# A change to a kernel

A Trainium2 kernel in raw Bass. Each change is traced through the code before it is run; then its result is given, and at the end why.

## The inputs

From the reference program:

~~~python
D_MODEL = 1024
BATCH = 1
SEQ = 256
DEPTH = 2
CHUNK = 64
POOL_WIDTH = D_MODEL // 2
POOL_WINDOWS = (2, 4, 8, 16)
N_POOL_GROUPS = len(POOL_WINDOWS)
POOL_GROUP = POOL_WIDTH // N_POOL_GROUPS
SB_WIDTH = D_MODEL - POOL_WIDTH
SB_HEAD_DIM = 64
SB_HEADS = SB_WIDTH // SB_HEAD_DIM
Q_BLOCK = 128
IN_WIDTH = POOL_WIDTH + 3 * SB_WIDTH
D_FF = 2816
N_EXPERTS = 8
TOP_K = 2
EXPERT_FF = 2816
MOE_BLOCK = 256
N_DENSE = (DEPTH + 1) // 2
N_MOE = DEPTH // 2
DN_ALPHA = (2 * DEPTH) ** 0.25
DN_BETA = (8 * DEPTH) ** -0.25
LN_EPS = 1e-5
HG_HEADS = 4
HG_KDIM = 128
HG_VDIM = 128
HG_CHUNK = 64
ATT_GROUPS = ((128, 1), (512, 4), (2048, 16))
N_GROUPS = 3
ATT_HEADS = 4
ATT_DIM = 128
ROPE_THETA = 500000.0
ROPE_DIM = ATT_DIM // 4
D_FF_2 = 4 * D_MODEL
EPS = 1e-6
HG_QK_W = HG_HEADS * HG_KDIM
HG_V_W = HG_HEADS * HG_VDIM
ATT_W = ATT_HEADS * ATT_DIM
ATT_QKV_W = 3 * N_GROUPS * ATT_W
SPLITS = (HG_QK_W, HG_QK_W, HG_V_W, HG_V_W, ATT_QKV_W, D_MODEL, D_MODEL)
def setup_inputs(seed=0):
    out = dict(first_inputs(seed))
    for name, value in second_inputs(seed + 1).items():
        if name != "x":
            out[name + "_2"] = value
    return out
def setup_inputs(seed=0):
    import zlib
    import numpy as np
    out = dict(_drawn_inputs(seed))
    spreads = {}
    factors = {'norm1_g_2': 5.761, 'hg_lower_bounds_2': 3.783, 'hg_norm_g_2': 7.642}
    for name, (base, spread) in spreads.items():
        noise = np.random.default_rng([zlib.crc32(name.encode()), seed]).standard_normal(out[name].shape)
        drawn = base * np.exp(spread * noise) if base else spread * noise
        out[name] = __import__('jax').numpy.asarray(drawn.astype(out[name].dtype))
    for name, factor in factors.items():
        out[name] = (out[name] * factor).astype(out[name].dtype)
    return out
~~~

## The kernel

This version passes the check below. Parts that the changes do not touch are left out, as marked.

~~~python
from contextlib import ExitStack, contextmanager
import numpy as np
import concourse.bass as bass
from concourse import mybir
F32 = mybir.dt.float32
F32R = mybir.dt.float32r
I8 = mybir.dt.int8
I32 = mybir.dt.int32
ALU = mybir.AluOpType
ACT = mybir.ActivationFunctionType
AX = mybir.AxisListType.X
P = 128
D = 1024
S = 256
TT = S // P
# ... lines 16 to 47 left out
LAYER_COLS = (2, 3, 0, 1, 4, 5, 6, 7) + tuple(range(8, 34))
# ... lines 49 to 52 left out
def shape_constants():
# ... lines 54 to 69 left out
    shared = {k: c[k] for k in ("ident", "ones")}
# ... lines 71 to 88 left out
    return shared, first, second, levels
# ... lines 90 to 137 left out
def mixer_loads(A, layer):
    w = A["w_in"][layer].rearrange("(k p) n -> p k n", p=P)
    return column_loads(w, [c for _, _, c in MIXER_COLS]) + row_loads(A["w_out"][layer], KT)
# ... lines 141 to 148 left out
    for layer in range(DEPTH):
# ... lines 150 to 189 left out
class Chip:
    def __init__(self, nc, A, const_at, ctx):
# ... lines 192 to 196 left out
        self.shared = self.sb("shared", A["const_shared"].shape[1])
# ... lines 198 to 204 left out
        self.banks = [ctx.enter_context(nc.psum_tensor(f"bank{i}", [P, 512], F32))[:, :] for i in range(8)]
        self.own_dve, self.own_act = Own(self.sem("own_dve")), Own(self.sem("own_act"))
# ... lines 207 to 218 left out
    def shared_const(self, name):
        at, n = self.const_at["shared"][name]
        return self.shared[:, at:at + n]
# ... lines 222 to 231 left out
        self.neg_ge, self.neg_ones, self.before = fc("neg_ge"), fc("neg_ones"), fc("before")
# ... lines 233 to 235 left out
    def area(self, name):
        with ExitStack() as stack:
            def take(what, n, a=None, b=None, dt=F32):
                v = stack.enter_context(self.nc.sbuf_tensor(f"{name}_{what}", [P, n], dt))[:, :]
# ... lines 240 to 243 left out
def sync_weights(k, st, upto):
    q = k.nc.sync
    while st.next_load <= min(upto, st.pieces - 1) // 2:
        i = st.next_load
        before = i - len(st.raw)
# ... lines 249 to 253 left out
        for lo, hi, src in load.parts:
            q.dma_start(raw[:, :, lo:hi], src).then_inc(st.landed[i % len(st.raw)], 16)
        st.next_load += 1
def scalar_casts(k, st, upto):
    q = k.nc.scalar
    while st.next_cast <= min(upto, st.pieces - 1):
        n = st.next_cast
        raw, high, _ = st.views(n)
        if n % 2 == 0:
            q.wait_ge(st.landed[n // 2 % len(st.raw)], st.landed_count(n // 2))
        if n >= len(st.high):
            q.wait_ge(st.used, n - len(st.high) + 1)
        q.copy(high, raw).then_inc(st.cast, 1)
        st.next_cast += 1
def vector_lows(k, st, upto):
    q = k.nc.vector
    while st.next_low <= min(upto, st.pieces - 1):
        n = st.next_low
        if not st.pool_makes[n]:
            raw, high, low = st.views(n)
            q.wait_ge(st.cast, n + 1)
            q.tensor_tensor(low, raw, high.bitcast(F32), ALU.subtract).then_inc(st.low_dve, 1)
        st.next_low += 1
def gpsimd_lows(k, st, upto):
    q = k.nc.gpsimd
    while st.next_pool_low <= min(upto, st.pieces - 1):
        n = st.next_pool_low
        if st.pool_makes[n]:
            raw, high, low = st.views(n)
            q.wait_ge(st.cast, n + 1)
            q.tensor_tensor(low, raw, high.bitcast(F32), ALU.subtract).then_inc(st.low_pool, 1)
        st.next_pool_low += 1
def tensor_piece(k, st):
    n = st.next_piece
    st.next_piece += 1
    k.nc.tensor.wait_ge(*st.low_made(n))
    return st.views(n)[1:]
def three(T, out, stationary, moving, start, stop):
    T.matmul(out, stationary[0], moving[0], start=start, stop=False, skip_group_check=True)
    T.matmul(out, stationary[0], moving[1], start=False, stop=False, skip_group_check=True)
    return T.matmul(out, stationary[1], moving[0], start=False, stop=stop, skip_group_check=True)
def product(k, piece, x, half, bank, rows):
    out = tile2(k.banks[bank])
    for j in range(2):
        for kk in range(KT // 2):
            i = half * (KT // 2) + kk
            mine = [v[:, i, j * P:(j + 1) * P] if rows else v[:, i, :] for v in x]
            w = [v[:, kk, :] if rows else v[:, kk, j * P:(j + 1) * P] for v in piece]
            mm = three(k.nc.tensor, out[:, j, :], mine if rows else w, w if rows else mine,
                       start=(i == 0 and j == 0), stop=(i == KT - 1))
    return mm
def row_product(k, piece, x, i, t, tiles, first_bank):
    for half in range(2):
        mm = three(k.nc.tensor, k.banks[first_bank + 2 * t + half], [v[:, i, t * P:(t + 1) * P] for v in x],
                   [v[:, 0, half * 512:(half + 1) * 512] for v in piece], start=(i == 0), stop=(i == tiles - 1))
    return mm
def tensor_tail(k, x, tiles, first_bank, ready):
    T = k.nc.tensor
    pieces = []
    for i in range(tiles - TAIL, tiles):
        pieces.append((i, tensor_piece(k, k.weights)))
        T.wait_ge(*ready(i))
    for i, piece in pieces:
        mm = row_product(k, piece, x, i, 0, tiles, first_bank)
# ... lines 318 to 333 stand in the diff
    for b in range(4):
        t, g = divmod(b, 2)
        q.wait_ge(k.sem("turned"), base + b + 1)
        q.copy(k.x[0][:, 4 * g:4 * g + 4, t * P:(t + 1) * P],
               k.banks[b].rearrange("p (k s) -> p k s", k=4)).then_inc(k.sem("x_high_made"), 1)
def vector_transposes(k):
    q = k.nc.vector
    base = 4 * k.transposed
    for b in range(4):
        t, g = divmod(b, 2)
        at = (slice(None), slice(4 * g, 4 * g + 4), slice(t * P, (t + 1) * P))
        q.wait_ge(k.sem("x_high_made"), base + b + 1)
        q.tensor_tensor(k.x[1][at], k.banks[b].rearrange("p (k s) -> p k s", k=4), k.x[0][at].bitcast(F32),
                        ALU.subtract).then_inc(k.sem("x_made"), 1)
def x_ready(k, half):
    return k.sem("x_made"), 4 * k.transposed + 3 + half
def scalar_root(k, src, dst):
    q = k.nc.scalar
    k.roots += 1
    q.wait_ge(k.sem("variance"), k.roots)
    q.activation(dst, src, ACT.Sqrt).then_inc(k.sem("root"), 1)
def scalar_root_ahead(k):
    k.nc.scalar.activation(k.stats[:, 56:57], k.shared_const("ones")[:, 0:1], ACT.Sqrt)
def vector_root(k, v, r):
    V, own = k.nc.vector, k.own_dve
    k.inverted += 1
    step = k.stats[:, 57:58]
    V.wait_ge(k.sem("root"), k.inverted)
    V.reciprocal(r, r).then_inc(own.sem, 1)
    V.wait_ge(own.sem, own.up())
    V.scalar_tensor_tensor(out=step, in0=r, scalar=v, in1=r, op0=ALU.mult, op1=ALU.mult).then_inc(own.sem, 1)
    V.wait_ge(own.sem, own.up())
    V.tensor_scalar(step, step, -0.5, 1.5, ALU.mult, ALU.add).then_inc(own.sem, 1)
    V.wait_ge(own.sem, own.up())
    V.tensor_tensor(r, r, step, ALU.mult).then_inc(own.sem, 1)
    V.wait_ge(own.sem, own.up())
def norm_columns(k, t):
    st = k.stats[:, 16 * t:16 * t + 12].rearrange("p (a b) -> p a b", a=2)
    mv = k.stats[:, 16 * t + 12:16 * t + 14]
    return st, mv, k.stats[:, 16 * t + 14:16 * t + 15], k.stats[:, 16 * t + 15:16 * t + 16]
def vector_layer_norm(k, t, gains_ready):
    V, own, h, gains = k.nc.vector, k.own_dve, k.h, k.gains
    st, mv, rstd, var = norm_columns(k, t)
    for i in range(2):
        V.bn_stats(st[:, i, :], h[:, t, i * 512:(i + 1) * 512]).then_inc(own.sem, 1)
        n = own.up()
    V.wait_ge(own.sem, n)
    V.bn_aggr(mv, st).then_inc(own.sem, 1)
    V.wait_ge(own.sem, own.up())
    V.tensor_scalar(var, mv[:, 1:2], LN_EPS, None, ALU.add).then_inc(k.sem("variance"), 1)
    V.wait_ge(*gains_ready)
    V.scalar_tensor_tensor(out=h[:, t, :], in0=h[:, t, :], scalar=mv[:, 0:1], in1=gains[:, 0, :],
                           op0=ALU.subtract, op1=ALU.mult).then_inc(own.sem, 1)
    own.up()
    vector_root(k, var, rstd)
    V.scalar_tensor_tensor(out=h[:, t, :], in0=h[:, t, :], scalar=rstd, in1=gains[:, 1, :],
                           op0=ALU.mult, op1=ALU.add).then_inc(k.sem("normed"), 1)
def scalar_layer_norm(k, t):
    _, _, rstd, var = norm_columns(k, t)
    scalar_root(k, var, rstd)
def vector_residual(k, first_bank, t, ready):
    V, own, h = k.nc.vector, k.own_dve, k.h
    V.wait_ge(*ready)
# ... lines 397 to 414 left out
def norm_ready(k, t):
    return k.sem("normed"), 2 * k.normed - 1 + t
def scalar_gains(k, g, b):
    k.nc.scalar.wait_ge(*norm_ready(k, 1))
# ... lines 419 to 536 left out
def gpsimd_pool(k, m, layer):
    G, own = k.nc.gpsimd, k.own_pool
    G.wait_ge(k.sem("projected"), 8 * layer + 2)
    src = m.uT
    for g, w_ in enumerate(POOL_WINDOWS):
        lag = w_ // 2
        dst = m.sums if g % 2 == 0 else m.lagged
        G.tensor_copy(dst[:, g:4, 0:lag], src[:, g:4, 0:lag]).then_inc(own.sem, 1)
        own.up()
        G.tensor_tensor(dst[:, g:4, lag:S], src[:, g:4, lag:S], src[:, g:4, 0:S - lag], ALU.add).then_inc(own.sem, 1)
        G.wait_ge(own.sem, own.up())
        src = dst
    for g in range(4):
        s_ = m.pooled(g)
        G.tensor_tensor(s_, s_, k.inv_count[:, g, :], ALU.mult).then_inc(own.sem, 1)
        G.wait_ge(own.sem, own.up())
        G.tensor_tensor(s_, s_, m.uT[:, g, :], ALU.subtract).then_inc(k.sem("pooled"), 1)
def tensor_pool(k, m, layer):
    T = k.nc.tensor
    for _ in range(3):
        yield
    T.wait_ge(k.sem("loaded_pool_w"), 16 * (layer + 1))
    for g in range(4):
        T.wait_ge(k.sem("pooled"), 4 * layer + g + 1)
        if g:
            T.wait_ge(k.sem("pool_scaled"), 4 * layer + g)
        T.matmul(k.banks[3][:, 0:256], m.pool_w[:, g, :], m.pooled(g), start=True, stop=True).then_inc(
            k.sem("pool_mapped"), 1)
        yield
        yield
def scalar_pool(k, m, layer):
    A_ = k.nc.scalar
    for _ in range(3):
        yield
    for g in range(4):
        yield
        A_.wait_ge(k.sem("pool_mapped"), 4 * layer + g + 1)
        A_.activation(m.pooled(g), k.banks[3][:, 0:256], ACT.Copy,
                      scale=k.vec("pool_scale", layer, 4)[:, g:g + 1]).then_inc(k.sem("pool_scaled"), 1)
        A_.wait_ge(k.sem("pool_scaled"), 4 * layer + g + 1)
        A_.copy(m.mix[0][:, g, :], m.pooled(g)).then_inc(k.sem("pool_high"), 1)
        yield
def vector_pool(k, m, layer):
    V = k.nc.vector
    for _ in range(3):
        yield
    for g in range(4):
        yield
        V.wait_ge(k.sem("pool_high"), 4 * layer + g + 1)
        V.tensor_tensor(m.mix[1][:, g, :], m.pooled(g), m.mix[0][:, g, :].bitcast(F32), ALU.subtract).then_inc(
            k.sem("pool_low"), 1)
        yield
def mix_ready(k, layer, i):
    if i < 4:
        return k.sem("pool_low"), 4 * layer + i + 1
    pair = i - 4
    return k.sem(f"stick_low{pair % 2}"), 2 * layer + pair // 2 + 1
def mixer_sides(pool, sticks):
    sides = Sides()
    sides.add(4, pool)
    for stick in sticks:
        sides.add(8, stick)
    return sides
def tensor_mixer(k, m, layer):
    T = k.nc.tensor
# ... lines 602 to 608 stand in the diff
            if c == 0:
                T.wait_ge(*x_ready(k, half))
            if c >= 3 and half == 0:
                T.wait_ge(k.sem("projected"), 8 * layer + c - 2)
            product(k, piece, k.x, half, c % 3, name == "v").then_inc(k.used, 1)
            sides.at(2 * c + half)
    for i in range(KT - TAIL):
        piece = tensor_piece(k, k.weights)
        T.wait_ge(*mix_ready(k, layer, i))
        if i == 0:
            T.wait_ge(k.sem("projected"), 8 * layer + 8)
            T.wait_ge(k.sem("pool_scaled"), 4 * layer + 4)
        for t in range(TT):
            mm = row_product(k, piece, m.mix, i, t, KT, 0)
        mm.then_inc(k.used, 1)
        sides.at(16 + i)
    sides.finish()
    tensor_tail(k, m.mix, KT, 0, lambda i: mix_ready(k, layer, i))
def scalar_mixer(k, m, layer):
    A_, base = k.nc.scalar, AT_MIXER[layer]
    sides = mixer_sides(scalar_pool(k, m, layer), [scalar_stick(k, m, layer, w) for w in range(2)])
    A_.dma_start(m.pool_w, k.A["pool_w"][layer].rearrange("g c d -> c g d")).then_inc(
        k.sem("loaded_pool_w"), 16)
    scalar_gains(k, k.A["ln1_g"][layer:layer + 1, :], k.A["ln1_b"][layer:layer + 1, :])
    scalar_transposes(k)
    for c, (name, j, _) in enumerate(MIXER_COLS):
        for half in range(2):
            i = 2 * c + half
            scalar_casts(k, k.weights, base + i + PAIRS - 1)
            sides.at(i)
        A_.wait_ge(k.used, base + 2 * c + 2)
        src = tile2(k.banks[c % 3])
        if name == "v":
            A_.copy(m.v[:, :, j * 256:(j + 1) * 256], src).then_inc(k.sem("projected"), 1)
        else:
            dst = {"u": m.uT, "q": m.qT, "k": m.kT}[name][:, 2 * j:2 * j + 2, :]
            A_.activation(dst, src, ACT.Copy, scale=0.125 if name == "q" else 1.0).then_inc(k.sem("projected"), 1)
        if layer == 1 and c == 1:
            scalar_lower_bounds(k)
    for i in range(16, 16 + KT - TAIL):
        scalar_casts(k, k.weights, base + i + PAIRS - 1)
        sides.at(i)
    scalar_casts(k, k.weights, base + N_MIXER)
    sides.finish()
    scalar_residual_norm(k, base + N_MIXER)
def vector_mixer(k, m, layer):
    base = AT_MIXER[layer]
    sides = mixer_sides(vector_pool(k, m, layer), [vector_stick(k, m, layer, w) for w in range(2)])
    vector_transposes(k)
    for i in range(16 + KT - TAIL):
        vector_lows(k, k.weights, base + i + PAIRS - 1)
        sides.at(i)
        if layer == 1 and i == 3:
            vector_lower_bounds(k)
    vector_lows(k, k.weights, base + N_MIXER)
    sides.finish()
    vector_residual_norm(k, 0, base + N_MIXER, (k.sem("loaded_gains"), 32 * (2 * layer + 1)))
def gpsimd_mixer(k, m, layer):
    base = AT_MIXER[layer]
    gpsimd_lows(k, k.weights, base + 7)
    gpsimd_pool(k, m, layer)
    gpsimd_lows(k, k.weights, base + N_MIXER + PAIRS - 1)
def bound_columns(k):
    at = k.const_at["vecs"]["hg_lb"]
    return k.vecs[:, at:at + 4], k.vecs[:, at + 4:at + 8], k.lbs[:, 16:20], k.lbs[:, 20:24], k.lbs[:, 24:28]
def vector_lower_bounds(k):
    V, own = k.nc.vector, k.own_dve
    lb0, lb1, x_, n_, l_ = bound_columns(k)
    V.tensor_tensor(x_, lb1, lb0, ALU.subtract).then_inc(k.sem("bounds_apart"), 1)
    V.memset(k.lbs[:, 0:4], -1.0e30)
    V.memset(k.lbs[:, 8:12], 0.0)
    V.wait_ge(k.sem("bounds_apart"), 1)
    V.wait_ge(k.sem("bounds_soft"), 1)
    V.scalar_tensor_tensor(out=k.lbs[:, 4:8], in0=x_, scalar=0.0, in1=l_, op0=ALU.min, op1=ALU.subtract).then_inc(
        own.sem, 1)
    V.wait_ge(own.sem, own.up())
    V.tensor_tensor(k.lbs[:, 12:16], k.lbs[:, 4:8], x_, ALU.subtract).then_inc(own.sem, 1)
    V.wait_ge(own.sem, own.up())
def scalar_lower_bounds(k):
    A_, own = k.nc.scalar, k.own_act
    lb0, lb1, x_, n_, l_ = bound_columns(k)
    A_.wait_ge(k.sem("bounds_apart"), 1)
    A_.activation(n_, x_, ACT.Abs).then_inc(own.sem, 1)
    A_.wait_ge(own.sem, own.up())
    A_.activation(l_, n_, ACT.Exp, scale=-1.0).then_inc(own.sem, 1)
    A_.wait_ge(own.sem, own.up())
    A_.activation(l_, l_, ACT.Ln, bias=1.0).then_inc(k.sem("bounds_soft"), 1)
class FfnArea:
    def __init__(self, take):
        self.levels_in = take("levels_in", (len(HG_LEVELS) + 1) * P)
        self.hid = [take(n, FT * S, FT, dt=F32R) for n in ("hid_high", "hid_low")]
# ... lines 700 to 706 stand in the diff
                piece = tensor_piece(k, k.weights)
                if j == 0 and which == 0:
                    T.wait_ge(*x_ready(k, half))
                if j >= 2 and half == 0:
                    T.wait_ge(k.sem("gate_out" if which == 0 else "gated"), j - 1)
                product(k, piece, k.x, half, 2 * (j % 2) + which, False).then_inc(k.used, 1)
    for i in range(FT - TAIL):
        piece = tensor_piece(k, k.weights)
        T.wait_ge(k.sem("hid_low"), i // 2 + 1)
        for t in range(TT):
            mm = row_product(k, piece, m.hid, i, t, FT, 4)
        mm.then_inc(k.used, 1)
    tensor_tail(k, m.hid, FT, 4, lambda i: (k.sem("hid_low"), i // 2 + 1))
def scalar_ffn(k, m):
    A_, base = k.nc.scalar, AT_FFN
    A_.wait_ge(*norm_ready(k, 1))
    A_.dma_start(k.second_const, k.A["const_second"]).then_inc(k.sem("loaded_second"), 16)
    A_.dma_start(m.levels_in, k.A["const_levels"]).then_inc(k.sem("loaded_levels"), 16)
    scalar_gains(k, k.A["ln2_g"][0:1, :], k.A["ln2_b"][0:1, :])
    scalar_transposes(k)
    for j in range(FT // 2):
        at = base + 4 * j
        scalar_casts(k, k.weights, at + PAIRS - 1)
        scalar_casts(k, k.weights, at + PAIRS)
        A_.wait_ge(k.used, at + 2)
        if j >= 2:
            A_.wait_ge(k.sem("hid_low"), j - 1)
        A_.activation(m.gate[j % 2], tile2(k.banks[2 * (j % 2)]), ACT.Silu).then_inc(k.sem("gate_out"), 1)
        scalar_casts(k, k.weights, at + PAIRS + 1)
        scalar_casts(k, k.weights, at + PAIRS + 2)
        A_.wait_ge(k.sem("gated"), j + 1)
        A_.copy(m.hid[0][:, 2 * j:2 * j + 2, :], m.gate[j % 2]).then_inc(k.sem("hid_high"), 1)
    for i in range(FT - TAIL):
        scalar_casts(k, k.weights, base + 2 * FT + i + PAIRS - 1)
    scalar_casts(k, k.weights, base + N_FFN)
    scalar_residual_norm(k, base + N_FFN)
def vector_ffn(k, m):
    V, base = k.nc.vector, AT_FFN
    vector_transposes(k)
    for j in range(FT // 2):
        at = base + 4 * j
        vector_lows(k, k.weights, at + PAIRS + 2)
        V.wait_ge(k.used, at + 4)
        V.wait_ge(k.sem("gate_out"), j + 1)
        V.tensor_tensor(m.gate[j % 2], tile2(k.banks[2 * (j % 2) + 1]), m.gate[j % 2], ALU.mult).then_inc(
            k.sem("gated"), 1)
        V.wait_ge(k.sem("hid_high"), j + 1)
        V.tensor_tensor(m.hid[1][:, 2 * j:2 * j + 2, :], m.gate[j % 2], m.hid[0][:, 2 * j:2 * j + 2, :].bitcast(F32),
                        ALU.subtract).then_inc(k.sem("hid_low"), 1)
    for i in range(FT - TAIL):
        vector_lows(k, k.weights, base + 2 * FT + i + PAIRS - 1)
    vector_lows(k, k.weights, base + N_FFN)
    vector_residual_norm(k, 4, base + N_FFN, (k.sem("loaded_gains"), 32 * 2))
def gpsimd_ffn(k, m):
    G = k.nc.gpsimd
    G.wait_ge(k.sem("loaded_levels"), 16)
    G.tensor_copy(k.hg_levels.rearrange("p l s -> p (l s)"), m.levels_in).then_inc(k.sem("levels_made"), 1)
    gpsimd_lows(k, k.weights, AT_FFN + N_FFN + PAIRS - 1)
class MoeArea:
    def __init__(self, take):
        self.router = take("router", KT * E, KT)
        self.router_split = take("router_split", KT * 2 * E, KT, dt=F32R)
        self.logits_T = take("logits_T", S)
        self.r = {n: take(n, TT * E, TT) for n in ("logits", "first", "rest", "second", "t0", "t1")}
        self.r.update({n: take(n, TT * (E + 1), TT) for n in ("sel", "gate")})
        self.mx = take("mx", 8)
        self.base = take("base", 2 * TT * (E + 1), 2, TT)
        self.pick, self.pickg = take("pick", TT * P, TT), take("pickg", TT * P, TT)
        self.pickT = [take(f"pickT{i}", TT * P, TT) for i in range(2)]
        self.xs = [[take(f"xs_{n}{i}", KT * SLOTS, KT, dt=F32R) for n in ("high", "low")] for i in range(2)]
        self.y = [take(f"y{i}", D) for i in range(2)]
        self.hidT = [take(n, FT * SLOTS, FT, dt=F32R) for n in ("hidT_high", "hidT_low")]
        self.gate_s, self.hid_s = [take(f"gate_s{i}", 256) for i in range(2)], [take(f"hid_s{i}", 256) for i in range(2)]
        self.total = take("total", TT * D, TT)
# ... lines 781 to 787 stand in the diff
        for v in k.x:
            mm = T.matmul(k.banks[4][0:2 * E, 0:S], m.router_split[:, i, :], v[:, i, :],
                          start=(i == 0 and v is k.x[0]), stop=(i == KT - 1 and v is k.x[1]))
    mm.then_inc(k.sem("logits"), 1)
    T.wait_ge(k.sem("logits_copied"), 1)
    for t in range(TT):
# ... lines 794 to 799 stand in the diff
    T.matmul(bank[:, E:2 * E], k.upto, sel[:, 1, 0:E], start=True, stop=False)
    T.matmul(bank[:, E:2 * E], ones, sel[:, 0, 0:E], start=False, stop=True)
    T.matmul(bank[:, 2 * E:3 * E], ones, sel[:, 0, 0:E], start=True, stop=False)
    T.matmul(bank[:, 2 * E:3 * E], ones, sel[:, 1, 0:E], start=False, stop=True).then_inc(k.sem("ranked"), 1)
def scalar_route(k, m):
    A_ = k.nc.scalar
    A_.dma_start(m.router, k.A["moe_router"][0].rearrange("(k p) e -> p k e", p=P)).then_inc(
        k.sem("loaded_router"), 16)
    scalar_gains(k, k.A["ln2_g"][1:2, :], k.A["ln2_b"][1:2, :])
    scalar_transposes(k)
    A_.wait_ge(k.sem("loaded_router"), 16)
    A_.copy(m.router_split[:, :, 0:E], m.router).then_inc(k.sem("router_high"), 1)
    A_.wait_ge(k.sem("logits"), 1)
    A_.copy(m.logits_T[0:2 * E, :], k.banks[4][0:2 * E, 0:S]).then_inc(k.sem("logits_copied"), 1)
    A_.wait_ge(k.sem("second_apart"), 1)
    A_.activation(m.mx[:, 4:6], m.mx[:, 4:6], ACT.Exp).then_inc(k.sem("second_share"), 1)
def vector_route(k, m):
    V, own, r, mx = k.nc.vector, k.own_dve, m.r, m.mx
    ones = k.shared_const("ones")
    def in_turn(inst):
        inst.then_inc(own.sem, 1)
        V.wait_ge(own.sem, own.up())
    def bc(col):
        return col.unsqueeze(2).to_broadcast((P, TT, E))
    def choose(source, sel, col):
        in_turn(V.tensor_reduce(mx[:, col:col + 2], source, AX, ALU.max))
        in_turn(V.tensor_tensor(r["t0"], source, bc(mx[:, col:col + 2]), ALU.is_equal))
        for t in range(TT):
            in_turn(V.tensor_tensor_scan(r["t1"][:, t, :], ones[:, 0:E], r["t0"][:, t, :], 0.0, ALU.mult, ALU.add))
        in_turn(V.tensor_scalar(r["t1"], r["t1"], 1.0, None, ALU.is_equal))
        in_turn(V.tensor_tensor(sel, r["t0"], r["t1"], ALU.mult))
    vector_transposes(k)
    V.wait_ge(k.sem("router_high"), 1)
    V.tensor_tensor(m.router_split[:, :, E:2 * E], m.router, m.router_split[:, :, 0:E].bitcast(F32),
                    ALU.subtract).then_inc(k.sem("router_low"), 1)
    V.wait_ge(k.sem("logits_turned"), 1)
    parts = k.banks[5][:, 0:TT * 2 * E].rearrange("p (t i e) -> p t i e", t=TT, i=2)
    in_turn(V.tensor_copy(r["logits"], parts[:, :, 0, :]))
    in_turn(V.tensor_tensor(r["logits"], r["logits"], parts[:, :, 1, :], ALU.add))
    choose(r["logits"], r["first"], 0)
    in_turn(V.scalar_tensor_tensor(out=r["rest"], in0=r["first"], scalar=-3.0e38, in1=r["logits"],
                                   op0=ALU.mult, op1=ALU.add))
    choose(r["rest"], r["second"], 2)
    V.tensor_tensor(mx[:, 4:6], mx[:, 2:4], mx[:, 0:2], ALU.subtract).then_inc(k.sem("second_apart"), 1)
    V.wait_ge(k.sem("second_share"), 1)
    in_turn(V.tensor_scalar(mx[:, 6:8], mx[:, 4:6], 1.0, None, ALU.add))
    in_turn(V.reciprocal(mx[:, 6:8], mx[:, 6:8]))
    in_turn(V.tensor_tensor(mx[:, 4:6], mx[:, 4:6], mx[:, 6:8], ALU.mult))
    in_turn(V.tensor_tensor(r["t0"], r["first"], bc(mx[:, 6:8]), ALU.mult))
    in_turn(V.tensor_tensor(r["t1"], r["second"], bc(mx[:, 4:6]), ALU.mult))
    V.wait_ge(k.sem("zeroed"), 4)
    in_turn(V.tensor_tensor(r["gate"][:, :, 0:E], r["t0"], r["t1"], ALU.add))
    V.tensor_tensor(r["sel"][:, :, 0:E], r["first"], r["second"], ALU.add).then_inc(k.sem("routed"), 1)
    V.wait_ge(k.sem("routed"), 1)
    V.wait_ge(k.sem("ranked"), 1)
    ranks = k.banks[5][:, 0:2 * E].rearrange("p (t e) -> p t e", t=TT)
    in_turn(V.tensor_scalar(m.base[:, 0, :, 0:E], ranks, -1.0, None, ALU.add))
# ... lines 857 to 973 left out
def no_scatter():
    for _ in range(5):
# ... lines 976 to 979 left out
def tensor_expert(k, m, u, sides):
    T, n, st = k.nc.tensor, u.n, u.st
    ident = k.shared_const("ident")
    def turn(j):
        bank = k.banks[2 + j % 2]
# ... lines 985 to 987 left out
        for i in range(2):
            mm = T.transpose(bank[:, i * P:(i + 1) * P], m.hid_s[j % 2][:, i * P:(i + 1) * P], ident)
# ... lines 990 to 1077 left out
def tensor_experts(k, m):
# ... lines 1079 to 1082 left out
    for _ in gather(0):
# ... lines 1084 to 1088 left out
    for _ in scatter(E - 1):
        pass
def scalar_experts(k, m):
    def gather(e):
        return scalar_gather(k, m, expert_turn(k, m, e))
    for _ in gather(0):
# ... lines 1095 to 1099 left out
def vector_experts(k, m):
# ... lines 1101 to 1104 left out
    for _ in gather(0):
# ... lines 1106 to 1111 left out
    for _ in scatter(E - 1):
        pass
    k.nc.vector.wait_ge(k.sem("added"), 4 * E)
def overflow(k, m, take):
# ... lines 1116 to 1120 left out
    with nc.If(any_over):
# ... lines 1122 to 1132 left out
        for j in range(OVER):
            u = Turn(m, st, E + j, bass.ds(whose[j], 1), 1, True)
            for q in (tensor_gather, scalar_gather, vector_gather):
                for _ in q(k, m, u):
# ... lines 1137 to 1140 left out
            for q in (tensor_scatter, vector_scatter):
                for _ in q(k, m, u):
# ... lines 1143 to 1163 left out
class HgArea:
    def __init__(self, take, layer):
# ... lines 1166 to 1174 left out
        self.xn = self.work[:, 0:TT * D].rearrange("p (t d) -> p t d", t=TT)
# ... lines 1176 to 1181 left out
class MlpArea:
    def __init__(self, take):
        self.hid = [take(n, NT2 * S, NT2, dt=F32R) for n in ("hid_high", "hid_low")]
        self.xn = take("xn", TT * D, TT)
# ... lines 1186 to 1188 left out
def scalar_rms(k, t, scratch, ready):
    A_ = k.nc.scalar
    ss, rstd = rms_columns(k, t)
    A_.wait_ge(*ready)
# ... lines 1193 to 1205 left out
def vector_add(k, first_bank, t, ready):
    V = k.nc.vector
    V.wait_ge(*ready)
# ... lines 1209 to 1211 left out
def layer_chunks():
    out, seen = [], {True: 0, False: 0}
    for n in range(len(LAYER_COLS)):
        bank = n % (4 if n < 2 else 3 if n < 26 else 2)
        by_dve = n in (0, 1, 4, 5)
        seen[by_dve] += 1
        out.append((bank, by_dve, seen[by_dve]))
    return out
CHUNKS = layer_chunks()
EVICTED = {by: sum(c[1] == by for c in CHUNKS) for by in (True, False)}
def chunk_evicted(k, layer, n):
    _, by_dve, count = CHUNKS[n]
# ... lines 1224 to 1228 left out
def tensor_recurrence(k, a, layer):
    T, n = k.nc.tensor, layer
    for _ in range(6):
# ... lines 1232 to 1532 left out
def vector_attention(k, a, layer, w):
    V, own, b0 = k.nc.vector, k.own_dve, 2 + 3 * w
    scale = float(P) ** -0.5
    masked, probs_T = a.masked[w], a.probs_T[w]
    first, second = masked[:, 0:384], masked[:, 384:1152]
    sec4 = second.rearrange("p (g n s) -> p g n s", g=3, n=2)
    own_mask, prev_mask = (k.second(n).rearrange("p (g s) -> p g s", g=3) for n in ("own_mask", "prev_mask"))
    st = k.stats[:, 48 + 8 * w:56 + 8 * w]
    for hd in range(w, ATT_HEADS, 2):
        n = 2 * layer + hd // 2
        yield
        V.wait_ge(k.sem(f"att_scored{w}"), n + 1)
        if hd == w:
            V.wait_ge(k.sem("o_hg_low"), layer + 1)
        V.scalar_tensor_tensor(out=first.rearrange("p (g s) -> p g s", g=3),
                               in0=k.banks[b0][:, 0:384].rearrange("p (g s) -> p g s", g=3), scalar=scale,
                               in1=own_mask, op0=ALU.mult, op1=ALU.add).then_inc(own.sem, 1)
        got = own.up()
        for b, g0, ng in ((b0 + 1, 0, 2), (b0 + 2, 2, 1)):
            src = k.banks[b][:, 0:ng * S].rearrange("p (g n s) -> p g n s", g=ng, n=2)
            for half, mask in ((0, prev_mask), (1, own_mask)):
                V.scalar_tensor_tensor(out=sec4[:, g0:g0 + ng, half, :], in0=src[:, :, half, :], scalar=scale,
                                       in1=mask[:, g0:g0 + ng, :], op0=ALU.mult, op1=ALU.add).then_inc(own.sem, 1)
                got = own.up()
        V.wait_ge(own.sem, got)
        V.tensor_reduce(st[:, 0:1], first, AX, ALU.max).then_inc(own.sem, 1)
        own.up()
        V.tensor_reduce(st[:, 1:2], second, AX, ALU.max).then_inc(own.sem, 1)
        V.wait_ge(own.sem, own.up())
        V.tensor_scalar(st[:, 2:4], st[:, 0:2], -1.0, None, ALU.mult).then_inc(k.sem(f"att_peak{w}"), 1)
        yield
        yield
        V.wait_ge(k.sem(f"att_exp{w}"), 2 * n + 2)
        V.reciprocal(st[:, 6:8], st[:, 4:6]).then_inc(own.sem, 1)
        V.wait_ge(own.sem, own.up())
        V.tensor_scalar(first, first, st[:, 6:7], None, ALU.mult).then_inc(own.sem, 1)
        own.up()
        V.tensor_scalar(second, second, st[:, 7:8], None, ALU.mult).then_inc(k.sem(f"att_weighed{w}"), 1)
        V.wait_ge(own.sem, own.n)
        yield
        yield
        V.wait_ge(k.sem(f"att_turned{w}"), 3 * n + 2)
        V.tensor_copy(probs_T[:, 3 * P:6 * P], k.banks[b0 + 1][:, 0:384]).then_inc(k.sem(f"att_kept_dve{w}"), 1)
        yield
        yield
        V.wait_ge(k.sem(f"att_high{w}"), n + 1)
        V.tensor_tensor(a.o_att[1][:, hd, :], k.banks[b0][:, 0:S], a.o_att[0][:, hd, :].bitcast(F32),
                        ALU.subtract).then_inc(k.sem(f"att_low{w}"), 1)
        yield
def layer_columns(k, layer, n, half):
    T = k.nc.tensor
    piece = tensor_piece(k, k.weights)
    if n == 0:
        T.wait_ge(*x_ready(k, half))
    before = bank_before(n)
    if half == 0 and before is not None:
        T.wait_ge(*chunk_evicted(k, layer, before))
    product(k, piece, k.x, half, CHUNKS[n][0], n in VH or VA <= n < AB).then_inc(k.used, 1)
# ... lines 1591 to 1597 stand in the diff
        for half in range(2):
            layer_columns(k, layer, n, half)
            sides.at(2 * n + half)
    sides.finish()
def scalar_evict(k, layer, n, dst, fn):
    q = k.nc.scalar
    q.wait_ge(k.used, AT_LAYER[layer] + 2 * n + 2)
    q.activation(dst, tile2(k.banks[CHUNKS[n][0]]), fn).then_inc(k.sem("evicted_act"), 1)
def scalar_layer_first(k, a, layer):
    A_, base = k.nc.scalar, AT_LAYER[layer]
    for i, name in enumerate(("norm1_g_2", "norm2_g_2")):
        A_.wait_ge(*norm_source(k, 1))
        A_.dma_start(k.gains[:, i, :], k.A[name][layer:layer + 1, :].partition_broadcast(P)).then_inc(
            k.sem("loaded_norms"), 16)
    for t in range(TT):
        scalar_rms(k, t, a.xn[:, t, :], norm_source(k, t))
    k.normed += 1
    scalar_transposes(k)
    sides = Sides()
    sides.add(AT_RECUR, scalar_recurrence(k, a, layer))
    for n in range(AB):
        for half in range(2):
            scalar_casts(k, k.weights, base + 2 * n + half + PAIRS - 1)
            sides.at(2 * n + half)
        if n in Q:
            scalar_evict(k, layer, n, a.q[:, 2 * (n - Q[0]):2 * (n - Q[0]) + 2, :], ACT.Silu)
        elif n in GH:
            scalar_evict(k, layer, n, a.g[:, 2 * (n - GH[0]):2 * (n - GH[0]) + 2, :], ACT.Sigmoid)
        elif QK <= n < VA:
            scalar_evict(k, layer, n, a.qkT[:, 2 * (n - QK):2 * (n - QK) + 2, :], ACT.Copy)
        elif VA <= n < AB:
            scalar_evict(k, layer, n, a.v_att[:, :, (n - VA) * 256:(n - VA + 1) * 256], ACT.Copy)
    sides.finish()
    k.normed -= 1
def vector_layer_first(k, a, layer):
    V, base = k.nc.vector, AT_LAYER[layer]
    for t in range(TT):
        vector_rms(k, t, a.xn[:, t, :], k.gains[:, 0, :], (k.sem("loaded_norms"), 32 * (layer + 1)))
    vector_transposes(k)
    sides = Sides()
    sides.add(AT_RECUR, vector_recurrence(k, a, layer))
    sides.add(AT_ROPE, vector_rope(k, a, layer))
    for n in range(AB):
        for half in range(2):
            vector_lows(k, k.weights, base + 2 * n + half + PAIRS - 1)
            sides.at(2 * n + half)
        if n in ZF + VH:
            V.wait_ge(k.used, base + 2 * n + 2)
            src = tile2(k.banks[CHUNKS[n][0]])
            dst = a.z_f[:, 2 * n:2 * n + 2, :] if n in ZF else a.v[:, :, (n - VH[0]) * 256:(n - VH[0] + 1) * 256]
            V.tensor_copy(dst, src).then_inc(k.sem("evicted_dve"), 1)
    sides.finish()
def gpsimd_layer_first(k, a, layer):
    G = k.nc.gpsimd
    G.wait_ge(*norm_ready(k, 1))
    G.memset(a.att[:, :, 0:2, :], 0.0).then_inc(k.sem("hg_cleared"), 1)
# ... lines 1654 to 1657 left out
def branch_pieces(k, src, which, i, sides, at, ready):
    T = k.nc.tensor
    for part in range(2):
        piece = tensor_piece(k, k.weights)
        if part == 0:
            for r in ready:
                T.wait_ge(*r)
        for u in range(4):
            for kk in range(2):
                c = 2 * part + kk
                mm = three(T, k.banks[u // 2][:, (u % 2) * S:(u % 2) * S + S],
                           [v[:, kk, u * P:(u + 1) * P] for v in piece], [v[:, c, :] for v in src],
# ... lines 1670 to 1672 left out
def tensor_layer_second(k, a, layer):
# ... lines 1674 to 1682 left out
    for which, src in ((0, a.o_hg), (1, a.o_att)):
        if which:
            sides.finish()
        for i in range(2):
            if which == 0 and i == 0:
                ready = [chunk_evicted(k, layer, len(LAYER_COLS) - 1), (k.sem("o_hg_low"), layer + 1)]
            else:
                ready = [(k.sem("branch_read"), 8 * layer + 4 * which + 2 * i)]
            if which and i == 0:
                ready += [(k.sem(f"att_low{w}"), 2 * layer + 2) for w in range(2)]
            branch_pieces(k, src, which, i, sides, at, ready)
# ... lines 1694 to 1714 left out
        scalar_evict(k, layer, n, a.gate_ab[:, 2 * (n - AB):2 * (n - AB) + 2, :], ACT.Sigmoid)
    at = 2 * len(LAYER_COLS)
    for which in range(2):
        if which:
            sides.finish()
        for i in range(2):
            for part in range(2):
                scalar_casts(k, k.weights, base + at + PAIRS - 1)
                sides.at(at)
                at += 1
            if which:
                for jj in range(2):
                    n = 4 * layer + 2 * i + jj + 1
                    A_.wait_ge(k.sem("y_summed"), n)
                    tiles = slice(4 * i + 2 * jj, 4 * i + 2 * jj + 2)
                    A_.copy(k.x[0][:, tiles, :], a.gate_ab[:, 8 + 4 * i + 2 * jj:10 + 4 * i + 2 * jj, :]).then_inc(
                        k.sem("y_high"), 1)
    for i in range(KT - TAIL):
        scalar_casts(k, k.weights, base + at + i + PAIRS - 1)
    scalar_casts(k, k.weights, base + at + KT)
def vector_layer_second(k, a, layer):
    V, own, base = k.nc.vector, k.own_dve, AT_LAYER[layer]
    sides = Sides()
    for w in range(2):
        sides.add(AT_ATT, vector_attention(k, a, layer, w))
    for i in range(AT_ATT, 2 * len(LAYER_COLS)):
        vector_lows(k, k.weights, base + i + PAIRS - 1)
        sides.at(i)
    at = 2 * len(LAYER_COLS)
    for which in range(2):
        if which:
            sides.finish()
        for i in range(2):
            for part in range(2):
                vector_lows(k, k.weights, base + at + PAIRS - 1)
                sides.at(at)
                at += 1
            for jj in range(2):
                tiles = slice(4 * i + 2 * jj, 4 * i + 2 * jj + 2)
                gates = a.gate_ab[:, 8 * which + 4 * i + 2 * jj:8 * which + 4 * i + 2 * jj + 2, :]
                V.wait_ge(k.used, base + at)
                V.wait_ge(*chunk_evicted(k, layer, len(LAYER_COLS) - 1))
                V.tensor_tensor(gates, tile2(k.banks[jj]), gates, ALU.mult).then_inc(k.sem("branch_read"), 1)
                if which:
                    n = 4 * layer + 2 * i + jj + 1
                    V.wait_ge(k.sem("branch_read"), 8 * layer + 4 + 2 * i + jj + 1)
                    V.tensor_tensor(gates, gates, a.gate_ab[:, tiles, :], ALU.add).then_inc(k.sem("y_summed"), 1)
                    V.wait_ge(k.sem("y_high"), n)
                    V.tensor_tensor(k.x[1][:, tiles, :], gates, k.x[0][:, tiles, :].bitcast(F32),
                                    ALU.subtract).then_inc(k.sem("y_low"), 1)
    for i in range(KT - TAIL):
        vector_lows(k, k.weights, base + at + i + PAIRS - 1)
    vector_lows(k, k.weights, base + at + KT)
    k.halves += 1
    vector_add(k, 4, 0, (k.sem("half_done"), k.halves))
    vector_add(k, 4, 1, (k.used, base + at + KT))
# ... lines 1771 to 1777 stand in the diff
            if j == 0:
                T.wait_ge(*x_ready(k, half))
            if j >= 4 and half == 0:
                T.wait_ge(k.sem("relu"), 16 * layer + j - 3)
            product(k, piece, k.x, half, j % 4, False).then_inc(k.used, 1)
    for i in range(NT2 - TAIL):
        piece = tensor_piece(k, k.weights)
        T.wait_ge(k.sem("up_low"), 16 * layer + i // 2 + 1)
        for t in range(TT):
            mm = row_product(k, piece, m.hid, i, t, NT2, 4)
        mm.then_inc(k.used, 1)
    tensor_tail(k, m.hid, NT2, 4, lambda i: (k.sem("up_low"), 16 * layer + i // 2 + 1))
def scalar_mlp(k, m, layer):
    A_, base = k.nc.scalar, AT_LAYER[layer] + AT_UP
    scalar_root_ahead(k)
    for t in range(TT):
        scalar_rms(k, t, m.xn[:, t, :], norm_source(k, t))
    scalar_casts(k, k.weights, base + PAIRS - 1)
    scalar_transposes(k)
    for j in range(NT2 // 2):
        n = 16 * layer + j
        scalar_casts(k, k.weights, base + 2 * j + PAIRS)
        A_.wait_ge(k.used, base + 2 * j + 2)
        if j >= 2:
            A_.wait_ge(k.sem("up_low"), n - 1)
        A_.activation(m.relu[j % 2], tile2(k.banks[j % 4]), ACT.Relu).then_inc(k.sem("relu"), 1)
        A_.wait_ge(k.sem("squared_up"), n + 1)
        A_.copy(m.hid[0][:, 2 * j:2 * j + 2, :], m.relu[j % 2]).then_inc(k.sem("up_high"), 1)
    for i in range(NT2 - TAIL):
        scalar_casts(k, k.weights, base + NT2 + i + PAIRS - 1)
    scalar_casts(k, k.weights, base + 2 * NT2)
    scalar_root_ahead(k)
def vector_mlp(k, m, layer):
    V, base = k.nc.vector, AT_LAYER[layer] + AT_UP
    for t in range(TT):
        vector_rms(k, t, m.xn[:, t, :], k.gains[:, 1, :], (k.sem("loaded_norms"), 32 * (layer + 1)))
    vector_lows(k, k.weights, base + PAIRS - 1)
    vector_transposes(k)
    for j in range(NT2 // 2):
        n = 16 * layer + j
        vector_lows(k, k.weights, base + 2 * j + PAIRS)
        V.wait_ge(k.sem("up_high"), n + 1)
        V.tensor_tensor(m.hid[1][:, 2 * j:2 * j + 2, :], m.relu[j % 2], m.hid[0][:, 2 * j:2 * j + 2, :].bitcast(F32),
                        ALU.subtract).then_inc(k.sem("up_low"), 1)
    for i in range(NT2 - TAIL):
        vector_lows(k, k.weights, base + NT2 + i + PAIRS - 1)
    vector_lows(k, k.weights, base + 2 * NT2)
    k.halves += 1
    vector_add(k, 4, 0, (k.sem("half_done"), k.halves))
    vector_add(k, 4, 1, (k.used, base + 2 * NT2))
def gpsimd_mlp(k, m, layer):
    G = k.nc.gpsimd
    for j in range(NT2 // 2):
        n = 16 * layer + j
        G.wait_ge(k.sem("relu"), n + 1)
        G.tensor_tensor(m.relu[j % 2], m.relu[j % 2], m.relu[j % 2], ALU.mult).then_inc(k.sem("squared_up"), 1)
# ... lines 1834 to 1837 left out
def scalar_first(k, const):
# ... lines 1839 to 1841 left out
    q.dma_start(k.shared, k.A["const_shared"]).then_inc(k.sem("loaded_shared"), 16)
# ... lines 1843 to 1855 left out
def final_norm(k):
    q, V, s = k.nc.scalar, k.nc.vector, k.nc.sync
    q.wait_ge(*norm_ready(k, 1))
# ... lines 1859 to 1862 left out
    for t in range(TT):
        vector_rms(k, t, k.h[:, t, :], k.gains[:, 0, :], (k.sem("loaded_final"), 16))
        s.wait_ge(*norm_ready(k, t))
        s.dma_start(k.A["out"][0, t * P:(t + 1) * P, :], k.h[:, t, :]).then_inc(k.sem("stored"), 16)
    s.wait_ge(k.sem("stored"), 16 * TT)
def write_program(nc, A, const_at):
    with ExitStack() as ctx:
# ... lines 1870 to 1908 left out
        for layer in range(DEPTH):
            k.normed += 1
            with k.area(f"layer{layer}") as take:
                a = LayerArea(take)
                with k.area(f"hg{layer}") as take_hg:
# ... lines 1914 to 1917 left out
                    tensor_layer_first(k, b, layer, b.xn)
# ... lines 1919 to 1935 left out
def lay_out(inputs):
    shared, first, second, levels = shape_constants()
    arrays, at = {}, {}
    arrays["const_shared"], at["shared"] = packed(shared)
# ... lines 1940 to 1945 left out
    for layer in range(DEPTH):
# ... lines 1947 to 1967 left out
~~~

## The check

Each version is built for the chip and then run in the instruction-level simulator with its race detector on. The run must end, and the outputs must be finite and agree with the reference within bounds. A version can fail by a data race, a semaphore race, a deadlock, NaN or inf, wrong values, a read of memory that it has not written, or a refusal by the build. The simulator fills memory that was never written with NaN and refuses most reads of bytes that still belong to an earlier tile. The race detector takes semaphore waits and drains, with what follows from them, as order. Queue order serves between TensorE's matmuls and transposes, except in the row-tile case below; on another engine it does not order a compute instruction's write after an earlier compute instruction's read, whatever the distance. It also counts as data races, when nothing orders them, two engines on one PSUM bank and 32-partition quadrant, reads included; two matmuls from different row tiles of one tiling mode into one bank and quadrant; and two Pool instructions in which different Q7 cores both read or both write the same 16 partitions, the cores being counted from each operand's start partition. A wait on an engine's compute instruction covers its earlier compute instructions. Most reads of SBUF or PSUM bytes last written under another tensor's name are refused, padding included.

## Change 1, to the kernel above

~~~diff
--- before.py
+++ after.py
@@ -318,16 +318,21 @@
     mm.then_inc(k.sem("half_done"), 1)
     for i, piece in pieces:
         row_product(k, piece, x, i, 1, tiles, first_bank).then_inc(k.used, 1)
-def tensor_transposes(k, src, ready):
+def tensor_spin(k, bank, times):
+    for _ in range(times):
+        k.nc.tensor.matmul(k.banks[bank][:, 0:2 * P], k.shared[:, 0:P], k.shared[:, 0:2 * P], start=True, stop=True)
+def tensor_transposes(k, src, ready, bank, spins):
     T = k.nc.tensor
     ident = k.shared_const("ident")
     for t in range(TT):
+        tensor_spin(k, bank, spins[t])
         T.wait_ge(*ready[t])
         for g in range(2):
             for i in range(4):
                 mm = T.transpose(k.banks[2 * t + g][:, i * P:(i + 1) * P],
                                  src[:, t, (4 * g + i) * P:(4 * g + i + 1) * P], ident)
             mm.then_inc(k.sem("turned"), 1)
+    tensor_spin(k, 7, spins[TT])
 def scalar_transposes(k):
     q = k.nc.scalar
     base = 4 * k.transposed
@@ -602,7 +607,7 @@
     sides = mixer_sides(tensor_pool(k, m, layer), [tensor_stick(k, m, layer, w) for w in range(2)])
     T.wait_ge(k.sem("loaded_shared"), 16)
     T.wait_ge(k.sem("loaded_consts"), 32)
-    tensor_transposes(k, k.h, [norm_ready(k, t) for t in range(TT)])
+    tensor_transposes(k, k.h, [norm_ready(k, t) for t in range(TT)], 3, (13, 11, 4) if layer else (0, 0, 4))
     for c, (name, j, _) in enumerate(MIXER_COLS):
         for half in range(2):
             piece = tensor_piece(k, k.weights)
@@ -700,7 +705,7 @@
         self.gate = [take(f"gate{i}", 512, 2) for i in range(2)]
 def tensor_ffn(k, m):
     T = k.nc.tensor
-    tensor_transposes(k, k.h, [norm_ready(k, t) for t in range(TT)])
+    tensor_transposes(k, k.h, [norm_ready(k, t) for t in range(TT)], 7, (13, 11, 4))
     for j in range(FT // 2):
         for which in range(2):
             for half in range(2):
@@ -781,7 +786,7 @@
 def tensor_route(k, m):
     T = k.nc.tensor
     ident, ones = k.shared_const("ident"), k.shared_const("ones")
-    tensor_transposes(k, k.h, [norm_ready(k, t) for t in range(TT)])
+    tensor_transposes(k, k.h, [norm_ready(k, t) for t in range(TT)], 7, (13, 11, 4))
     T.wait_ge(*x_ready(k, 1))
     T.wait_ge(k.sem("router_low"), 1)
     for i in range(KT):
@@ -794,6 +799,7 @@
         mm = T.transpose(k.banks[5][:, t * 2 * E:(t + 1) * 2 * E], m.logits_T[0:2 * E, t * P:(t + 1) * P],
                          ident[0:2 * E, 0:2 * E])
     mm.then_inc(k.sem("logits_turned"), 1)
+    tensor_spin(k, 7, 10)
     T.wait_ge(k.sem("routed"), 1)
     bank, sel = k.banks[5], m.r["sel"]
     T.matmul(bank[:, 0:E], k.upto, sel[:, 0, 0:E], start=True, stop=True)
@@ -1591,7 +1597,7 @@
 def tensor_layer_first(k, a, layer, src):
     T = k.nc.tensor
     sides = Sides()
-    tensor_transposes(k, src, [norm_ready(k, t) for t in range(TT)])
+    tensor_transposes(k, src, [norm_ready(k, t) for t in range(TT)], 3, (14 if layer else 40, 2, 5))
     sides.add(AT_RECUR, tensor_recurrence(k, a, layer))
     sides.add(AT_ROPE, tensor_rope(k, a, layer))
     for n in range(AB):
@@ -1771,7 +1777,7 @@
 AT_UP = 2 * len(LAYER_COLS) + 8 + KT
 def tensor_mlp(k, m, layer):
     T = k.nc.tensor
-    tensor_transposes(k, m.xn, [norm_ready(k, t) for t in range(TT)])
+    tensor_transposes(k, m.xn, [norm_ready(k, t) for t in range(TT)], 3, (8, 2, 5))
     for j in range(NT2 // 2):
         for half in range(2):
             piece = tensor_piece(k, k.weights)
~~~

### Trace

1. The hunks, in order.
 - Hunk 1: new `tensor_spin` issues `times` fp32 matmuls into `k.banks[bank][:, 0:256]`, reading `k.shared[:, 0:128]` and `k.shared[:, 0:256]`. They carry no semaphore. `tensor_transposes` gains `bank, spins`: `spins[0]` before the first ready wait, `spins[1]` between the two tiles, `spins[2]` into bank 7 at the end.
 - Hunk 2: mixer, bank 3, (0,0,4) in layer 0 and (13,11,4) in layer 1.
 - Hunk 3: FFN, bank 7, (13,11,4).
 - Hunk 4: MoE route, bank 7, (13,11,4).
 - Hunk 5: route, ten spins into bank 7 between `logits_turned` and the `routed` wait.
 - Hunk 6: `tensor_layer_first`, bank 3, (40,2,5) in layer 0 and (14,2,5) in layer 1.
 - Hunk 7: `tensor_mlp`, bank 3, (8,2,5).

2. Operands of the spin. Stationary is [128,128] fp32, moving [128,256] fp32, output [128,256] fp32, 1 KiB of a 2 KiB bank. The Trainium skill's PSUM page allows 512 fp32 columns in one bank, so this fits. `tensor_pool` already issues an fp32 matmul to `k.banks[3][:, 0:256]` with `start=True, stop=True`. Is `k.shared` 256 columns wide? It packs `ident` and `ones`. `ident` is the identity for [128,128] transposes, so 128 columns. `ones` is the stationary operand of `T.matmul(bank[:, E:2 * E], ones, sel[:, 0, 0:E], ...)` whose output has 128 partitions, so 128 columns as well. 128 + 128 = 256, and the slice ends exactly there.

3. Are those bytes written first? In the first phase `T.wait_ge(k.sem("loaded_shared"), 16)` stands before `tensor_transposes`, and the only printed write is the DMA in `scalar_first`. Every later spin is behind that wait on TensorE's queue. The values are zeros and ones, hence finite.

4. Semaphores. Spins neither wait nor increment. `turned` still rises once per g, four per transposition: the increment stays on `mm`, set by the last transpose of the inner loop. `scalar_transposes` waiting `base + b + 1` is unchanged. No count changes, so no semaphore race or new wait cycle arises here.

5. Within a transposition: t=0 spins `bank`, then writes banks 0 and 1; t=1 spins `bank`, then writes banks 2 and 3; the last spins go to bank 7. With bank 3, do spins corrupt the transposes? Spins for t=1 precede the transposes into bank 3 on the same TensorE queue, and ScalarE reads bank 3 only after `turned` reaches base+4. The t=0 spins touch neither 0 nor 1. The end spins are in bank 7, not in banks 0–3 that ScalarE and VectorE are reading. Later groups start with `start=True`, as in `row_product` at `i == 0`, so spin sums are not added in.

6. Mixer layer 0: no pre-spins; four into bank 7 after both norm waits. No earlier phase has printed reads of bank 7. Closed.

7. Mixer layer 1, 13 spins into bank 3 before `norm_ready(0)`. Does VectorE still read bank 3 from the FFN? FFN products use bank `2 * (j % 2) + which`: 11 values of j, so the last use of bank 3 is j=9, read by the `gated` multiply. TensorE then waits `hid_low` at `i // 2 + 1`, for i=21 the value 11. `hid_low` for j=9 follows that multiply on VectorE, and a wait covers earlier instructions. Of the FFN products ScalarE reads the gate banks only, 0 and 2. The FFN residual reads begin at bank 4 (`vector_residual_norm(k, 4, ...)`), so not bank 3. The four spins into 7 come after `norm_ready(1)`, after both residual tiles. Closed.

8. FFN, 13 spins into bank 7 before the norm. The mixer residual is in banks 0–3 (`vector_residual_norm(k, 0, ...)`), so bank 7 avoids the running reads. Could the sticks still be reading bank 7? Their bodies are left out. The tail and the loop together wait `mix_ready(i)` for i=4..7, which is `stick_low0` and `stick_low1` up to `2 * layer + 2`, the final outputs of both sticks. Those are VectorE lows, made from ScalarE highs of the same result in the pattern used elsewhere. The printed waits cover reads that lead to these outputs; nothing printed shows a later one.

9. Route, bank 7: the same argument with layer 1's `stick_low` counts. The ten extra spins: VectorE reads bank 5 while they run and ScalarE has copied bank 4 (`logits_copied` was waited). Bank 7 is separate from both. The K=16 transposes of logits write bank 5, so no row-tile clash is made in bank 7. Closed.

10. `tensor_layer_first`, layer 0: 40 spins into bank 3 before the norm, after the experts. `turn(j)` uses `k.banks[2 + j % 2]`, so bank 3 holds transposed hidden tiles. Their readers build `hidT`, which TensorE must consume for the expert's down product, so those reads should be covered. Does the closing `scatter(E - 1)` leave bank 3 to VectorE? Its banks and the end of `overflow` are left out. Scatters are handed to `tensor_expert` as `sides` beside the turns, which makes sharing banks 2 and 3 unlikely but does not prove it. This stays open as the least visible place.

11. `tensor_layer_first`, layer 1: the preceding MLP uses bank 3 for j%4=3, read by the Relu on ScalarE. TensorE has waited `up_low` for all 16 j; the chain `relu` → `squared_up` → `up_high` → `up_low` covers the last Relu, j=15. `vector_add(k, 4, ...)` is in banks 4–7, disjoint from 3. The five spins into 7 follow `norm_ready(1)`; `vector_rms` for tile 1 comes after `vector_add` on VectorE, so bank 7 has been read. Closed.

12. `tensor_mlp`, 8 spins into bank 3: attention w=0 has `b0 = 2`, so bank 3 is `b0 + 1`, read by the masking and by the `probs_T` copy. TensorE waits `att_low{w}` at `2 * layer + 2` before the second branch, and those reads precede `att_low` on VectorE. ScalarE's share feeds the product behind `att_high`. The branch banks are 0 and 1, and the projection ends in 4–7 where `vector_add` reads. The two spins at t=1 also hit bank 3; the five at the end hit bank 7 after both norms, hence after `vector_add` on 6 and 7. Closed.

13. Weighing. The bank choice follows the preceding phase: 7 where residuals are in 0–3, and 3 where they are in 4–7. The riskiest new access is the 40-spin write to bank 3 after the experts, whose last readers are partly unseen; for the traced transitions, `stick_low`, `hid_low`, `up_low`, `att_low` and `norm_ready(1)` close the reads. No wrong value, count change or illegal operand appears. The forecast is a pass, with a PSUM bank conflict as the main alternative.

Verdict before the run: it passes the check (chance of passing: 83 in 100).

### Result

The version passed the check. It also gave the right result on a Trainium2 chip.

## Why change 1 passed

A near version failed with a data race:

~~~text
PsumBankConflict: PSUM bank conflict (core 0): DVE READ(bank7) and the earlier PE WRITE(bank7) both use PSUM bank 7, partitions 0-31, and nothing orders them: the earlier instruction is PE instruction #1937 and engine DVE is only synchronized with PE instructions through #1924.
Prior Instruction I-4205 :  PE Matmult out=[dt.float32@bank7_set:[[512, 128], [1, 256]]] in=[dt.float32@shared_set:[[256, 128], [1, 256]], dt.float32@shared_set:[[256, 128], [1, 128]]] start_tensor_calc=True stop_tensor_calc=True tile_size=(128, 128) tile_position=(0, 0) 
[cut]
~~~

From that version to this one:

~~~diff
--- before.py
+++ after.py
@@ -333,5 +333,5 @@
                                  src[:, t, (4 * g + i) * P:(4 * g + i + 1) * P], ident)
             mm.then_inc(k.sem("turned"), 1)
-    tensor_spin(k, bank, spins[TT])
+    tensor_spin(k, 7, spins[TT])
 def scalar_transposes(k):
     q = k.nc.scalar
@@ -608,5 +608,5 @@
     T.wait_ge(k.sem("loaded_shared"), 16)
     T.wait_ge(k.sem("loaded_consts"), 32)
-    tensor_transposes(k, k.h, [norm_ready(k, t) for t in range(TT)], 7, (13, 11, 4) if layer else (0, 0, 4))
+    tensor_transposes(k, k.h, [norm_ready(k, t) for t in range(TT)], 3, (13, 11, 4) if layer else (0, 0, 4))
     for c, (name, j, _) in enumerate(MIXER_COLS):
         for half in range(2):
~~~

The deciding place is layer 1's mixer. Its 13 spins are issued before `T.wait_ge(*ready[t])`, while VectorE may still be evacuating the FFN result. `row_product` puts that result in `first_bank + 2 * t + half`, and with first bank 4 tile 1 ends in bank 7. `vector_residual_norm(k, 4, ...)` reads from bank 4 up. The passing line gives those spins bank 3, which the residual does not use. Bank 3's last FFN reader is the `gated` multiply at j=9, and TensorE waits `hid_low` up to 11 before its last down products, so that read is ordered.

The near version passed 7 in the same mixer call. The message names a DVE read of bank 7 against a PE write whose inputs are both `shared_set`, which is a spin. It is PE instruction #1937, and VectorE is synchronized only through #1924, 13 earlier, matching `spins[0]`. The message does not name the call, but the diff leaves only the layer 1 mixer: the FFN and route calls, also 13 into bank 7, are the same in the version that passed and follow residuals that start at bank 0, and layer 0's mixer has no spins before its waits. The diff's other line sends the last spins to bank 7, so that the calls with bank 3 do not end by writing the bank whose transposes ScalarE and VectorE are reading.

The deciding rule, stated by the message and by the Trainium skill's PSUM page, is that two engines must be ordered on one bank and quadrant, whatever the addresses.

The trace in hindsight. Step 7 decided it: it set the FFN residual at bank 4 upward against bank 3, and closed the j=9 read through `hid_low`. Step 2's inferred 256-column width of `shared` is confirmed by the message's row of 256.

Steps 8 to 12 rested partly on left-out bodies: the sticks, the scatter and expert end, ScalarE's attention and `vector_add`. Step 10 called sharing with the scatter "unlikely" and left it open; the simulator pass shows no conflict flagged there, and the chip run gave the right result.

To carry over. When filler matmuls are issued ahead of a wait, check that their PSUM bank is outside the banks the previous phase's evacuation is still reading, call by call, and that an earlier TensorE wait covers that bank's last reader.
